# A change to a kernel

A Trainium2 kernel in Tile for eight cores. Each change is traced through the code before it is run; then its result is given, and at the end why.

## The inputs

From the reference program:

~~~python
D_MODEL = 1024
BATCH = 1
SEQ = 256
DEPTH = 1
GRID_W = 64
DA_HEADS = 4
DA_HEAD_DIM = 64
DA_V_DIM = 2 * DA_HEAD_DIM
DA_WIDTH = DA_HEADS * DA_V_DIM
Q_BLOCK = 128
ROPE_THETA = 10000.0
NA_HEADS = 8
NA_HEAD_DIM = 64
NA_WIDTH = NA_HEADS * NA_HEAD_DIM
NA_KH_MAX = 8
NA_KW = 16
N_BRANCHES = 2
IN_COLS = 3 * DA_WIDTH + 3 * NA_WIDTH + N_BRANCHES * D_MODEL
IN_SPLITS = (DA_WIDTH, 2 * DA_WIDTH, 3 * DA_WIDTH,
             3 * DA_WIDTH + NA_WIDTH, 3 * DA_WIDTH + 2 * NA_WIDTH,
             3 * DA_WIDTH + 3 * NA_WIDTH)
N_EXPERTS = 32
TOP_K = 4
D_EXPERT = 1024
SWIGLU_ALPHA = 1.702
SWIGLU_LIMIT = 7.0
MOE_BLOCK = 256
LN_EPS = 1e-5
RMS_EPS = 1e-5
DEEPNORM_ALPHA = (2 * DEPTH) ** 0.25
DEEPNORM_BETA = (8 * DEPTH) ** -0.25
kernel_name = "hybrid_diffattn_natten_moe_deepnorm"
~~~

The reference program's inputs, by name, type and shape, before any split over the cores:

~~~text
x: bfloat16 [1, 256, 1024]
w_in: bfloat16 [1, 1024, 5120]
b_in: bfloat16 [1, 5120]
lambda_q1: bfloat16 [1, 64]
lambda_k1: bfloat16 [1, 64]
lambda_q2: bfloat16 [1, 64]
lambda_k2: bfloat16 [1, 64]
subln_g: bfloat16 [1, 128]
rpb: bfloat16 [1, 8, 15, 31]
w_branch_da: bfloat16 [1, 512, 1024]
w_branch_na: bfloat16 [1, 512, 1024]
w_out: bfloat16 [1, 1024, 1024]
ln1_g: bfloat16 [1, 1024]
ln1_b: bfloat16 [1, 1024]
w_router: bfloat16 [1, 1024, 32]
b_router: bfloat16 [1, 32]
w_mlp1: bfloat16 [1, 32, 1024, 2048]
b_mlp1: bfloat16 [1, 32, 2048]
w_mlp2: bfloat16 [1, 32, 1024, 1024]
b_mlp2: bfloat16 [1, 32, 1024]
ln2_g: bfloat16 [1, 1024]
ln2_b: bfloat16 [1, 1024]
~~~

## The kernel

This version passes the check below. Parts that the changes do not touch are left out, as marked.

~~~python
import numpy as np
import concourse.bass as bass
from concourse import mybir
BF = mybir.dt.bfloat16
F32 = mybir.dt.float32
ALU = mybir.AluOpType
ACT = mybir.ActivationFunctionType
AX = mybir.AxisListType
ALL8 = ("core_a", "core_b", "hbm")
GROUPS = [list(range(8))]
ALPHA = float(2.0 ** 0.25)
LAM_INIT = 0.2
EPS = 1e-5
PIECES = ((0, 512), (512, 768), (768, 1024))
BIG = 512.0
def input_shard_spec():
    return {
        "rpb": (None, ALL8, None, None),
        "w_branch_da": (None, None, ALL8),
        "w_branch_na": (None, None, ALL8),
        "w_out": (None, None, ALL8),
        "w_mlp1": (None, ALL8, None, None),
        "b_mlp1": (None, ALL8, None),
        "w_mlp2": (None, ALL8, None, None),
        "b_mlp2": (None, ALL8, None),
    }
def _consts():
    import ml_dtypes
    P = 128
# ... lines 30 to 32 left out
    cos = np.tile(np.cos(ang), (4, 1))
    sin = np.tile(np.sin(ang), (4, 1))
# ... lines 35 to 39 left out
    mask = np.concatenate([np.tile(mask[m::2].reshape(32, 32, 2).transpose(0, 2, 1).reshape(32, 64)[::-1], (4, 1)) for m in range(2)], axis=1)
    parts = dict(cos=cos, sin=sin, mask=mask)
    offs, o = {}, 0
    for n, a in parts.items():
        offs[n] = (o, o + a.shape[1])
        o += a.shape[1]
    return np.concatenate(list(parts.values()), axis=1).astype(ml_dtypes.bfloat16), offs
def kernel(tc, ins, outs):
    nc = tc.nc
    out = outs[0]
    P = 128
    const_np, offs = _consts()
    const_dram = nc.inline_tensor(const_np, name="kconst")
    ps_ = nc.sync.partition_id()
    pa_ = nc.scalar.partition_id()
    pv_ = nc.vector.partition_id()
    pv4 = nc.snap(pv_ * 4, engines=[mybir.EngineType.DVE])
    pv128 = nc.snap(pv_ * 128, engines=[mybir.EngineType.DVE])
    pp_ = nc.gpsimd.partition_id()
    import contextlib
    with contextlib.ExitStack() as stack:
        cp = stack.enter_context(tc.sbuf_pool(name="cp", bufs=1))
        w1p = stack.enter_context(tc.sbuf_pool(name="w1p", bufs=1))
        w2p = stack.enter_context(tc.sbuf_pool(name="w2p", bufs=1))
        ap_ = stack.enter_context(tc.sbuf_pool(name="ap", bufs=1))
        tp = stack.enter_context(tc.sbuf_pool(name="tp", bufs=10))
        sp = stack.enter_context(tc.sbuf_pool(name="sp", bufs=2))
        psp = stack.enter_context(tc.psum_pool(name="psp", bufs=8))
        def psum(dt=F32, name="ps"):
            n = 512 if dt == F32 else 1024
            return psp.tile([P, n], dt, name=name, tag="ps")
        def order_after(d, first, reason):
            tc.add_manual_dep(d.ins, first.ins.name, mybir.DependencyInfo(mybir.DependencyClass.NoSync, mybir.DependencyReason.DATA), reason=reason)
            return d
        x_sb = cp.tile([P, 2, 1024], BF, name="x_sb", tag="tA")
        x = ins["x"]
        nc.sync.dma_start(out=x_sb[:], in_=x[0].rearrange("(p c) d -> p c d", c=2))
        const = cp.tile([P, const_np.shape[1]], BF, name="const")
        ident = cp.tile([P, 128], BF, name="ident")
        iof = cp.tile([P, 128], BF, name="iof")
        dif = cp.tile([P, 128], F32, name="dif")
        nc.gpsimd.iota(dif[:], pattern=[[-1, 128]], base=0, channel_multiplier=1, allow_small_or_imprecise_dtypes=True)
        dfl = cp.tile([P, 128], F32, name="dfl")
        nc.gpsimd.iota(dfl[:], pattern=[[-32, 4], [1, 32]], base=-31, channel_multiplier=1, allow_small_or_imprecise_dtypes=True)
        nc.gpsimd.iota(iof[:], pattern=[[1, 128]], base=0, channel_multiplier=0, allow_small_or_imprecise_dtypes=True)
        nc.vector.tensor_scalar(out=ident[:], in0=dif[:], scalar1=0.0, scalar2=None, op0=ALU.is_equal)
        perm = cp.tile([P, 128], BF, name="perm")
        dv = dif[:].rearrange("p (b h f) -> p b h f", b=2, h=2)
# ... lines 88 to 90 left out
        flip = cp.tile([P, 128], BF, name="flip")
        nc.vector.tensor_scalar(out=flip[:], in0=dfl[:], scalar1=0.0, scalar2=None, op0=ALU.is_equal)
        lst = cp.tile([P, 128], BF, name="lst")
        nc.vector.tensor_scalar(out=lst[:], in0=dif[:], scalar1=0.0, scalar2=None, op0=ALU.is_lt)
        bits = cp.tile([1, 4], F32, name="bits")
        for i in range(4):
            nc.vector.memset(bits[:, i:i + 1], float(1 << i))
        warm = cp.tile([1, 1], F32, name="warm")
        nc.vector.memset(warm[:], 0.0)
        nc.scalar.activation(warm[:], warm[:], ACT.Exp)
        def cst(n):
            a, b = offs[n]
            return const[:, a:b]
        w_in = ins["w_in"]
        wda = cp.tile([P, 8, 3, 128], BF, name="wda", tag="tB")
        wna = cp.tile([P, 8, 3, 64], BF, name="wna", tag="tE")
        wgt = cp.tile([P, 8, 2, 128], BF, name="wgt", tag="tC")
# ... lines 108 to 111 left out
        for s in range(3):
            nc.sync.dma_start(out=wda[:, :, s, :], in_=da_v[:, :, s, bass.ds(h_s, 1), :].rearrange("p j h c -> p j (h c)"))
        for s in range(3):
            nc.sync.dma_start(out=wna[:, :, s, :], in_=na_v[:, :, s, bass.ds(ps_, 1), :].rearrange("p j h c -> p j (h c)"))
        for s in range(2):
            nc.sync.dma_start(out=wgt[:, :, s, :], in_=g_v[:, :, s, bass.ds(ps_, 1), :].rearrange("p j h c -> p j (h c)"))
        b_in = ins["b_in"]
        h_a = pa_ // 2
        b40 = cp.tile([40, 128], BF, name="b40")
        nc.scalar.dma_start(out=b40[:], in_=b_in[0].rearrange("(h c) -> h c", c=128))
        b80 = cp.tile([80, 64], BF, name="b80")
        nc.scalar.dma_start(out=b80[:], in_=b_in[0].rearrange("(h c) -> h c", c=64))
        bv = cp.tile([1, 192], BF, name="bv")
        nc.scalar.dma_start(out=bv[:, 0:128], in_=b_in[0, 1024:1536].rearrange("(h c) -> h c", c=128)[bass.ds(h_a, 1), :])
        nc.scalar.dma_start(out=bv[:, 128:192], in_=b_in[0, 2560:3072].rearrange("(h c) -> h c", c=64)[bass.ds(pa_, 1), :])
        nc.scalar.dma_start(out=const[:], in_=const_dram[:, :])
        rpb = ins["rpb"]
        toep = cp.tile([P, 4, 66], BF, name="toep")
        for r in range(4):
            src = bass.AP(tensor=rpb[0, 0, 0, 0:1].tensor, offset=(7 - r) * 31 + 14 - 62, ap=[[2, 32], [31, 4], [1, 65]])
            nc.scalar.dma_start(out=toep[32 * r:32 * r + 32, :, 0:65], in_=src)
        lamt = cp.tile([1, 4, 64], BF, name="lamt")
        for i, n in enumerate(["lambda_q1", "lambda_q2", "lambda_k1", "lambda_k2"]):
            nc.gpsimd.dma_start(out=lamt[:, i, :], in_=ins[n][0:1, :])
        subg = cp.tile([P, 1], BF, name="subg")
        nc.gpsimd.dma_start(out=subg[:], in_=ins["subln_g"][0, :].rearrange("(p o) -> p o", o=1))
        wbda = cp.tile([64, 4, 2, 128], BF, name="wbda")
        nc.sync.dma_start(out=wbda[:], in_=ins["w_branch_da"][0].rearrange("(h q s) c -> q h s c", q=64, s=2))
        wbna = cp.tile([P, 4, 128], BF, name="wbna")
        nc.sync.dma_start(out=wbna[:], in_=ins["w_branch_na"][0].rearrange("(p s) c -> p s c", s=4))
        wo = cp.tile([P, 8, 128], BF, name="wo")
        nc.sync.dma_start(out=wo[:], in_=ins["w_out"][0].rearrange("(p s) c -> p s c", s=8))
        wr = cp.tile([P, 8, 32], BF, name="wr")
        nc.gpsimd.dma_start(out=wr[:], in_=ins["w_router"][0].rearrange("(j p) c -> p j c", p=P))
        gb = cp.tile([16, 128], BF, name="gb")
        nc.gpsimd.dma_start(out=gb[0:8, :], in_=ins["ln1_g"][0].rearrange("(j p) -> j p", p=P))
        nc.gpsimd.dma_start(out=gb[8:16, :], in_=ins["ln1_b"][0].rearrange("(j p) -> j p", p=P))
        brt = cp.tile([P, 32], BF, name="brt")
        nc.gpsimd.dma_start(out=brt[:], in_=bass_bcast(ins["b_router"][0:1, :], P))
        b1 = cp.tile([4, 2048], BF, name="b1")
        nc.gpsimd.dma_start(out=b1[:], in_=ins["b_mlp1"][0])
        b2 = cp.tile([4, 1024], BF, name="b2")
        nc.gpsimd.dma_start(out=b2[:], in_=ins["b_mlp2"][0])
        g2s = cp.tile([4, 2, 256], BF, name="g2s")
        for i, n in enumerate(["ln2_g", "ln2_b"]):
            nc.gpsimd.dma_start(out=g2s[:, i, :], in_=ins[n][0].rearrange("(q f) -> q f", q=4))
        W1, W2 = ins["w_mlp1"], ins["w_mlp2"]
        NW1, NW2 = 19, 8
        w1b = [w1p.tile([P, 2048], BF, name=f"w1b{i}") for i in range(NW1)]
        w2b = [w2p.tile([P, 2, 1024], BF, name=f"w2b{i}") for i in range(NW2)]
        w1o = [[], [], [], []]
        w2o = [[], [], [], []]
        for e in range(4):
            for j in range(8):
                if e * 8 + j < NW1:
                    w1o[e] += [(1, e, j, 0, 1024), (1, e, j, 1024, 2048)]
                else:
                    w1o[e] += [(1, e, j, 0, 2048)]
            if e == 2:
                w2o[e] += [(2, e, i, 0, 1024) for i in range(4)]
            elif e < 2:
                w2o[e] += [(2, e, i, h, h + 512) for i in range(4) for h in (0, 512)]
            else:
                w2o[e] += [(2, e, i, a, b) for a, b in PIECES for i in range(4)]
        order = w1o[0] + w2o[0] + w1o[1] + w2o[1] + w1o[2] + w1o[3] + w2o[2] + w2o[3]
        early = 48 + 2 * (NW1 - 16)
        def slot_of(l):
            return (1, (l[1] * 8 + l[2]) % NW1) if l[0] == 1 else (2, (l[1] * 4 + l[2]) % NW2)
        def w1t(e, j):
            return w1b[(e * 8 + j) % NW1]
        def w2t(e, m):
            return w2b[(e * 4 + m // 2) % NW2][:, m % 2]
        def load(k, e, j, a, b):
            if k == 1:
                return nc.sync.dma_start(out=w1t(e, j)[:, a:b], in_=W1[0, e, j * P:(j + 1) * P, a:b])
            return nc.sync.dma_start(
                out=w2b[(e * 4 + j) % NW2][:, :, a:b],
                in_=W2[0, e, j * 2 * P:(j + 1) * 2 * P, a:b].rearrange("(m p) c -> p m c", p=P))
        flow = []
        for l in order[:early]:
# ... lines 192 to 194 left out
            back, i = size, len(flow) - 2
            while i >= 0 and back + flow[i][1] <= 5:
                back += flow[i][1]
                i -= 1
            if i >= 0:
                tc.add_manual_dep(d.ins, flow[i][0].ins.name, mybir.DependencyInfo(mybir.DependencyClass.Sync, mybir.DependencyReason.DATA), reason="bounded queue")
        ones = cp.tile([P, 128], BF, name="ones")
        nc.vector.memset(ones[:], 1.0)
        epsr = cp.tile([1, 132], F32, name="epsr")
# ... lines 204 to 206 left out
        nhalf = cp.tile([P, 2], F32, name="nhalf")
        nc.vector.memset(nhalf[:], -0.5)
        xT = cp.tile([P, 8, 256], BF, name="xT", tag="tD")
        for c in range(2):
            pt = psum(BF, "xtp")
            for j in range(8):
                nc.tensor.transpose(pt[:, j * 128:(j + 1) * 128], x_sb[:, c, j * 128:(j + 1) * 128], ident[:])
            v = pt[:].rearrange("p (j t) -> p j t", j=8)
            nc.vector.tensor_copy(xT[:, 0:4, c * P:(c + 1) * P], v[:, 0:4, :])
            nc.scalar.copy(xT[:, 4:8, c * P:(c + 1) * P], v[:, 4:8, :])
        xs = cp.tile([P, 256], F32, name="xs")
        xs_i = nc.vector.tensor_scalar(out=xs[:], in0=xT[:, bass.ds(pv_, 1), :].rearrange("p o t -> p (o t)"), scalar1=ALPHA, scalar2=None, op0=ALU.mult)
        pbt = psum(BF, "pbt")
        nc.tensor.transpose(pbt[:, 0:40], b40[:], ident[0:40, 0:40])
        nc.tensor.transpose(pbt[0:64, 64:144], b80[:], ident[0:80, 0:80])
        ball = cp.tile([P, 40], F32, name="ball")
        nc.vector.tensor_copy(ball[:], pbt[:, 0:40])
        ball64 = cp.tile([64, 80], F32, name="ball64")
        nc.vector.tensor_copy(ball64[:], pbt[0:64, 64:144])
        bcol = cp.tile([P, 6], F32, name="bcol")
# ... lines 227 to 233 left out
        bias_na = cp.tile([P, 2, 256], BF, name="bias_na")
# ... lines 235 to 245 left out
        qk = tp.tile([P, 2, 256], BF, name="qk", tag="t1k")
# ... lines 247 to 250 left out
        t1 = tp.tile([P, 2, 256], BF, name="t1", tag="t1k")
        nc.vector.tensor_tensor(out=t1[:], in0=qk[:], in1=cst("cos").unsqueeze(1).to_broadcast([P, 2, 256]), op=ALU.mult)
        t2 = tp.tile([P, 2, 256], BF, name="t2", tag="t1k")
        nc.vector.tensor_tensor(out=t2[:], in0=psr[:].rearrange("p (s t) -> p s t", s=2), in1=cst("sin").unsqueeze(1).to_broadcast([P, 2, 256]), op=ALU.mult)
        kr = tp.tile([P, 256], BF, name="kr", tag="t1k")
        nc.vector.tensor_tensor(out=kr[:], in0=t1[:, 1, :], in1=t2[:, 1, :], op=ALU.add)
        qr = tp.tile([P, 128], BF, name="qr", tag="t1k")
# ... lines 258 to 266 left out
        v_sb = cp.tile([P, 2, 192], BF, name="v_sb")
# ... lines 268 to 272 left out
        qn = cp.tile([64, 2, 256], BF, name="qn")
        nc.vector.tensor_scalar(out=qn[:, 0, :], in0=psn[0:64, 0:256], scalar1=bcol[0:64, 2:3], scalar2=0.125, op0=ALU.add, op1=ALU.mult)
        nc.scalar.activation(qn[:, 1, :], psn[0:64, 256:512], ACT.Identity, bias=bcol[0:64, 3:4])
        lprod = tp.tile([1, 2, 64], F32, name="lprod", tag="t1k")
        nc.vector.tensor_tensor(out=lprod[:], in0=lamt[:, 0:2, :], in1=lamt[:, 2:4, :], op=ALU.mult)
        lsum = cp.tile([1, 2], F32, name="lsum")
        nc.vector.tensor_reduce(out=lsum[:], in_=lprod[:], axis=AX.X, op=ALU.add)
        lexp = cp.tile([1, 2], F32, name="lexp")
        nc.scalar.activation(lexp[:], lsum[:], ACT.Exp)
        nlam1 = cp.tile([1, 1], F32, name="nlam1")
# ... lines 283 to 285 left out
        neglam = cp.tile([P, 1], F32, name="neglam")
        nc.vector.tensor_copy(neglam[:], plam[:, 0:1])
        sg02 = cp.tile([P, 1], F32, name="sg02")
        nc.vector.tensor_scalar(out=sg02[:], in0=subg[:], scalar1=(1.0 - LAM_INIT) * 128.0 ** 0.5, scalar2=None, op0=ALU.mult)
        ss = [psum(name="ss0"), psum(name="ss1")]
        mx = cp.tile([P, 2], F32, name="mx")
        nmx = cp.tile([P, 2], F32, name="nmx")
        sums = cp.tile([P, 2], F32, name="sums")
        pp = tp.tile([P, 2, 256], BF, name="pp", tag="t1k")
# ... lines 295 to 300 left out
        nmax = cp.tile([P, 2], F32, name="nmax")
        nneg = cp.tile([P, 2], F32, name="nneg")
        nsum = cp.tile([P, 2], F32, name="nsum")
        pn = tp.tile([P, 2, 256], BF, name="pn", tag="t1k")
# ... lines 305 to 316 left out
        bgh = cp.tile([P, 2], F32, name="bgh")
        nc.vector.tensor_scalar(out=bgh[:], in0=bcol[:, 4:6], scalar1=0.5, scalar2=None, op0=ALU.mult)
        gth = cp.tile([P, 2, 256], F32, name="gth")
        for s in range(2):
            nc.scalar.activation(gth[:, s, :], psg[:, s * 256:(s + 1) * 256], ACT.Tanh, bias=bgh[:, s:s + 1], scale=0.5)
        rs = cp.tile([P, 2], F32, name="rs")
        nc.vector.reciprocal(rs[:], sums[:])
        rl = cp.tile([P, 1], F32, name="rl")
        nc.vector.tensor_tensor(out=rl[:], in0=rs[:, 1:2], in1=neglam[:], op=ALU.mult)
        wa = tp.tile([P, 256], BF, name="wa", tag="t1k")
        nc.vector.tensor_scalar(out=wa[:], in0=pp[:, 0, :], scalar1=rs[:, 0:1], scalar2=None, op0=ALU.mult)
        ww = tp.tile([P, 256], BF, name="ww", tag="t1k")
        nc.vector.scalar_tensor_tensor(out=ww[:], in0=pp[:, 1, :], scalar=rl[:], in1=wa[:], op0=ALU.mult, op1=ALU.add)
        nrec = cp.tile([P, 2], F32, name="nrec")
        nc.vector.reciprocal(nrec[:], nsum[:])
        pnn = tp.tile([P, 2, 256], BF, name="pnn", tag="t1k")
# ... lines 333 to 335 left out
        for k in range(2):
            nc.tensor.transpose(pwt[:, k * 128:(k + 1) * 128], ww[:, k * 128:(k + 1) * 128], ident[:])
        wT = tp.tile([P, 2, 128], BF, name="wT", tag="t1k")
        nc.vector.tensor_copy(wT[:].rearrange("p k q -> p (k q)"), pwt[:, 0:256])
# ... lines 340 to 343 left out
        for k in range(2):
            for m in range(2):
                nc.tensor.transpose(pnt[:, k * 256 + m * 128:k * 256 + (m + 1) * 128], pnn[:, m, k * 128:(k + 1) * 128], ident[:])
        pT = tp.tile([P, 2, 256], BF, name="pT", tag="t1k")
        nc.vector.tensor_copy(pT[:].rearrange("p k q -> p (k q)"), pnt[:, 0:512])
# ... lines 349 to 351 left out
        nbT = tp.tile([64, 256], BF, name="nbT", tag="t1k")
        nc.scalar.copy(nbT[:], psnb[0:64, 0:256])
        sq = tp.tile([P, 128], F32, name="sq", tag="t1k")
        ssq = cp.tile([P, 1], F32, name="ssq")
        nc.scalar.activation(sq[:], pso[:, 0:128], ACT.Square, accum_out=ssq[:])
        rr = cp.tile([P, 1], F32, name="rr")
        msq = cp.tile([P, 1], F32, name="msq")
        nc.vector.tensor_scalar(out=msq[:], in0=ssq[:], scalar1=128.0 * EPS, scalar2=None, op0=ALU.add)
        nc.gpsimd.tensor_tensor(out=rr[:], in0=msq[:], in1=nhalf[:, 0:1], op=ALU.pow)
        oa = tp.tile([P, 128], BF, name="oa", tag="t1k")
        nc.vector.tensor_scalar(out=oa[:], in0=pso[:, 0:128], scalar1=rr[:], scalar2=None, op0=ALU.mult)
        pat = psum(BF, "pat")
        nc.tensor.transpose(pat[:, 0:128], oa[:], ident[:])
        aT = cp.tile([P, 128], BF, name="aT")
        nc.vector.tensor_scalar(out=aT[:], in0=pat[:, 0:128], scalar1=sg02[:], scalar2=None, op0=ALU.mult)
        aall = cp.tile([64, 2, 8, 128], BF, name="aall")
        nball = cp.tile([P, 4, 256], BF, name="nball", tag="tA")
        with tc.collective(replica_groups=GROUPS, shared_outs=[aall[:], nball[:]], sems=2) as cc:
            inc1 = cc.remote_dma_broadcast_einops(aall[:], aT[:], remote_sem=cc.sems[0], repeat="R (q s) f -> S q s R f", sizes=dict(s=2))
            inc2 = cc.remote_dma_broadcast_einops(nball[:], nbT[:], remote_sem=cc.sems[1], repeat="R (q s) f -> S (R q) s f", sizes=dict(s=4))
            cc.wait_inc(cc.sems[0], inc1, acquire=[aall[:]])
            cc.wait_inc(cc.sems[1], inc2, acquire=[nball[:]])
        late = {}
        def consts_late():
            pgb = psum(BF, "pgb")
            nc.tensor.transpose(pgb[:, 0:16], gb[:], ident[0:16, 0:16])
            gbc = cp.tile([P, 2, 8], F32, name="gbc")
            nc.vector.tensor_copy(gbc[:].rearrange("p a j -> p (a j)"), pgb[:, 0:16])
            gw = cp.tile([P, 8, 2, 32], BF, name="gw")
# ... lines 381 to 385 left out
            cgb = cp.tile([P, 2, 32], F32, name="cgb")
            nc.vector.tensor_copy(cgb[:, 0, :], pcg[:, 0:32])
            nc.vector.tensor_tensor(out=cgb[:, 1, :], in0=pcg[:, 32:64], in1=brt[:], op=ALU.add)
            gws = cp.tile([P, 32], F32, name="gws")
            nc.vector.tensor_copy(gws[:], gw[:, bass.ds(pv_, 1), 0, :].rearrange("p o k -> p (o k)"))
            blk4 = cp.tile([P, 32], F32, name="blk4")
            order_after(nc.vector.tensor_reduce(out=blk4[:], in_=ident[:].rearrange("p (b k) -> p b k", k=4), axis=AX.X, op=ALU.add), mg_i, "after the merge")
            bdf = cp.tile([P, 128], F32, name="bdf")
            nc.vector.tensor_scalar(out=bdf[:].rearrange("p (b k) -> p b k", k=4), in0=blk4[:].unsqueeze(2).to_broadcast([P, 32, 4]), scalar1=0.25, scalar2=None, op0=ALU.mult)
            sel = cp.tile([16, 2, 128], BF, name="sel")
            for i in range(2):
                order_after(nc.vector.tensor_copy(sel[:, i, :], ident[0:16, bass.ds(pv_ + 8 * i, 1)].to_broadcast([16, 128])), mg_i, "after the merge")
            sel4 = cp.tile([4, 128], BF, name="sel4")
            order_after(nc.vector.tensor_copy(sel4[:].rearrange("k (a q) -> k a q", q=4), ident[0:4, 0:4].unsqueeze(1).to_broadcast([4, 32, 4])), mg_i, "after the merge")
            pgs = psum(name="pgs")
            for i in range(2):
                nc.tensor.matmul(pgs[:, i * 128:(i + 1) * 128], sel[:, i, :], gb[:], start=True, stop=True)
            pg2 = psum(name="pg2")
            nc.tensor.matmul(pg2[:], sel4[:], g2s[:].rearrange("q i f -> q (i f)"), start=True, stop=True)
            gbsA = cp.tile([P, 2, 128], F32, name="gbsA")
            nc.vector.tensor_scalar(out=gbsA[:], in0=pgs[:, 0:256].rearrange("p (i f) -> p i f", i=2), scalar1=ALPHA, scalar2=None, op0=ALU.mult)
            g2 = cp.tile([P, 2, 256], BF, name="g2")
            nc.scalar.copy(g2[:].rearrange("p i f -> p (i f)"), pg2[:])
            oneh = cp.tile([4, 4, 128], BF, name="oneh")
            order_after(nc.vector.tensor_copy(oneh[:], ident[0:4, 0:4].unsqueeze(2).to_broadcast([4, 4, 128])), mg_i, "after the merge")
            late.update(gbc=gbc, cgb=cgb, gws=gws, bdf=bdf, oneh=oneh, gbsA=gbsA, g2=g2)
        psy = psum(name="psy")
        for h in range(4):
            for s in range(2):
                nc.tensor.matmul(psy[:, 0:256], wbda[:, h, s, :], aall[:, s, 2 * h:2 * h + 2, :].rearrange("p r t -> p (r t)"), start=(h == 0 and s == 0), stop=(h == 3 and s == 1))
        for s in range(4):
            nc.tensor.matmul(psy[:, 256:512], wbna[:, s, :], nball[:, s, :], start=(s == 0), stop=(s == 3))
        ma = tp.tile([P, 256], F32, name="ma", tag="t1k")
        nc.vector.scalar_tensor_tensor(out=ma[:], in0=gth[:, 0, :], scalar=1.0, in1=psy[:, 0:256], op0=ALU.add, op1=ALU.mult)
        mb_ = tp.tile([P, 256], F32, name="mb_", tag="t1k")
        nc.vector.scalar_tensor_tensor(out=mb_[:], in0=gth[:, 1, :], scalar=1.0, in1=psy[:, 256:512], op0=ALU.add, op1=ALU.mult)
        mg = tp.tile([P, 256], BF, name="mg", tag="t1k")
        mg_i = nc.vector.tensor_tensor(out=mg[:], in0=ma[:], in1=mb_[:], op=ALU.add)
        mall = cp.tile([P, 8, 256], BF, name="mall", tag="tB")
        with tc.collective(replica_groups=GROUPS, shared_outs=[mall[:]], sems=1) as cc:
            inc = cc.remote_dma_broadcast_einops(mall[:], mg[:], remote_sem=cc.sems[0], repeat="R (q s) f -> S (R q) s f", sizes=dict(s=8))
            consts_late()
            cc.wait_inc(cc.sems[0], inc, acquire=[mall[:]])
        gbc, cgb, gws, bdf, oneh, gbsA, g2 = (late[n] for n in ("gbc", "cgb", "gws", "bdf", "oneh", "gbsA", "g2"))
        psz = psum(name="psz")
        for j in range(8):
            nc.tensor.matmul(psz[:, 0:256], wo[:, j, :], mall[:, j, :], start=(j == 0), stop=(j == 7))
        zT = tp.tile([P, 256], F32, name="zT", tag="t1k")
        nc.vector.scalar_tensor_tensor(out=zT[:], in0=psz[:, 0:256], scalar=0.5, in1=xs[:], op0=ALU.mult, op1=ALU.add)
        zTb = tp.tile([P, 256], BF, name="zTb", tag="t1k")
        nc.scalar.copy(zTb[:], zT[:])
        psl = psum(name="psl")
        for c in range(2):
            nc.tensor.matmul(psl[:, c * 32:(c + 1) * 32], zT[:, c * P:(c + 1) * P], gws[:], start=True, stop=True)
        pzt = psum(BF, "pzt")
        for c in range(2):
            nc.tensor.transpose(pzt[:, c * 128:(c + 1) * 128], zTb[:, c * P:(c + 1) * P], ident[:])
        zb = cp.tile([P, 2, 128], BF, name="zb")
        nc.scalar.copy(zb[:].rearrange("p c k -> p (c k)"), pzt[:, 0:256])
        stl = cp.tile([P, 2, 38], F32, name="stl")
        nc.vector.tensor_copy(stl[:, :, 0:32], psl[:, 0:64].rearrange("p (c k) -> p c k", c=2))
        for c in range(2):
            nc.vector.bn_stats(out=stl[:, c, 32:38], in_=pzt[:, c * 128:(c + 1) * 128])
        stall = cp.tile([P, 8, 76], F32, name="stall", tag="tE")
        zall = cp.tile([P, 8, 256], BF, name="zall", tag="tA")
        with tc.collective(replica_groups=GROUPS, shared_outs=[stall[:], zall[:]], sems=2) as cc:
            inc1 = cc.remote_dma_broadcast_einops(stall[:], stl[:].rearrange("p c k -> p (c k)"), remote_sem=cc.sems[0], repeat="R p f -> S p R f")
            inc2 = cc.remote_dma_broadcast_einops(zall[:], zb[:].rearrange("p c k -> p (c k)"), remote_sem=cc.sems[1], repeat="R p f -> S p R f")
            cc.wait_inc(cc.sems[0], inc1, acquire=[stall[:]])
            cc.wait_inc(cc.sems[1], inc2, acquire=[zall[:]])
        mv = cp.tile([P, 2, 2], F32, name="mv")
        st6 = tp.tile([P, 2, 48], F32, name="st6", tag="t1k")
        nc.vector.tensor_copy(st6[:].rearrange("p c (r k) -> p c r k", k=6), stall[:].rearrange("p r (c k) -> p c r k", c=2)[:, :, :, 32:38])
        for c in range(2):
            nc.vector.bn_aggr(out=mv[:, c, :], in_=st6[:, c, :])
        rstd = cp.tile([P, 2], F32, name="rstd")
        vare = cp.tile([P, 2], F32, name="vare")
        nc.vector.tensor_scalar(out=vare[:], in0=mv[:, :, 1], scalar1=EPS, scalar2=None, op0=ALU.add)
        nc.gpsimd.tensor_tensor(out=rstd[:], in0=vare[:], in1=nhalf[:], op=ALU.pow)
        nmu = cp.tile([P, 2], F32, name="nmu")
        nc.vector.tensor_scalar(out=nmu[:], in0=mv[:, :, 0], scalar1=-1.0, scalar2=None, op0=ALU.mult)
        nmr = cp.tile([P, 2], F32, name="nmr")
        nc.vector.tensor_tensor(out=nmr[:], in0=nmu[:], in1=rstd[:], op=ALU.mult)
        xh = cp.tile([P, 2, 8, 128], BF, name="xh", tag="tC")
        for c in range(2):
            nc.scalar.activation(xh[:, c], zall[:].rearrange("p r (c k) -> p c r k", c=2)[:, c], ACT.Identity, bias=nmr[:, c:c + 1], scale=rstd[:, c:c + 1])
        lraw = tp.tile([P, 2, 32], F32, name="lraw", tag="t1k")
        nc.vector.tensor_reduce(out=lraw[:], in_=stall[:].rearrange("p r (c k) -> p c k r", c=2)[:, :, 0:32, :], axis=AX.X, op=ALU.add)
        lg = tp.tile([P, 2, 32], F32, name="lg", tag="t1k")
        lg2 = cp.tile([P, 2, 32], F32, name="lg2")
        top8 = cp.tile([P, 2, 8], F32, name="top8")
        mk4 = cp.tile([P, 2, 4], BF, name="mk4")
# ... lines 478 to 485 left out
        nm4 = cp.tile([P, 2, 4], BF, name="nm4")
# ... lines 487 to 491 left out
        nc.tensor.matmul(ppos[:, 8:12], ones[:], mk4[:, 1, :], start=False, stop=False)
        nc.tensor.matmul(ppos[:, 0:8], ident[:], nm4[:].rearrange("p c e -> p (c e)"), start=False, stop=True)
        pos = cp.tile([P, 8], BF, name="pos")
        nc.vector.tensor_copy(pos[:], ppos[:, 0:8])
        S = cp.tile([P, 2, 4, 128], BF, name="S")
        def select(p):
            nc.vector.tensor_tensor(
                out=S[:].rearrange("p c e s -> p (c e) s"),
                in0=iof[:].unsqueeze(1).to_broadcast([P, 8, 128]),
                in1=p[:].unsqueeze(2).to_broadcast([P, 8, 128]),
                op=ALU.is_equal,
            )
        select(pos)
        cnt4 = cp.tile([1, 4], F32, name="cnt4")
        nc.vector.tensor_copy(cnt4[:], ppos[0:1, 8:12])
        cs = cp.tile([1, 4], F32, name="cs")
        big = cp.tile([1, 4], F32, name="big")
# ... lines 509 to 511 left out
        flag = cp.tile([1, 1], mybir.dt.int32, name="flag")
        nc.vector.tensor_tensor(out=flag[:], in0=cs[:, 0:1], in1=cs[:, 2:3], op=ALU.max)
        xg = cp.tile([P, 8, 4, 128], BF, name="xg", tag="tB")
        def gather():
            for j in range(8):
                pxg = psum(name="pxg")
                for c in range(2):
                    nc.tensor.matmul(pxg[:], xh[:, c, j, :], S[:, c].rearrange("p e s -> p (e s)"), start=(c == 0), stop=(c == 1))
                dst = xg[:, j].rearrange("p e s -> p (e s)")
                if j % 2 == 0:
                    nc.vector.tensor_scalar(out=dst, in0=pxg[:], scalar1=gbc[:, 0, j:j + 1], scalar2=gbc[:, 1, j:j + 1], op0=ALU.mult, op1=ALU.add)
                else:
                    nc.scalar.activation(dst, pxg[:], ACT.Identity, bias=gbc[:, 1, j:j + 1], scale=gbc[:, 0, j:j + 1])
        gather()
        gt4 = cp.tile([P, 2, 4], BF, name="gt4")
        g4T = cp.tile([4, 256], BF, name="g4T")
        xres = cp.tile([P, 2, 1024], BF, name="xres", tag="tD")
        def gating():
            ntop = cp.tile([P, 2], F32, name="ntop")
            nc.vector.tensor_scalar(out=ntop[:], in0=top8[:, :, 0], scalar1=-1.0, scalar2=None, op0=ALU.mult)
            ex = ap_.tile([P, 2, 32], F32, name="ex", tag="ex")
            gu = ap_.tile([P, 2, 32], F32, name="gu", tag="gu")
            gsum = cp.tile([P, 2], F32, name="gsum")
# ... lines 535 to 537 left out
            grec = cp.tile([P, 2], F32, name="grec")
            nc.vector.reciprocal(grec[:], gsum[:])
            for c in range(2):
                nc.vector.tensor_scalar(out=gt4[:, c, :], in0=gu[:, c, bass.ds(pv4, 4)], scalar1=grec[:, c:c + 1], scalar2=None, op0=ALU.mult)
            nc.gpsimd.memset(xres[:], 0.0)
            xsl = ap_.tile([P, 2, 128], F32, name="xsl", tag="xsl")
            for c in range(2):
                nc.vector.tensor_scalar(out=xsl[:, c, :], in0=zb[:, c, :], scalar1=nmu[:, c:c + 1], scalar2=rstd[:, c:c + 1], op0=ALU.add, op1=ALU.mult)
            nc.vector.tensor_tensor(out=xsl[:], in0=xsl[:], in1=gbsA[:, 0, :].unsqueeze(1).to_broadcast([P, 2, 128]), op=ALU.mult)
            nc.vector.tensor_tensor(out=xres[:, :, bass.ds(pv128, 128)], in0=xsl[:], in1=gbsA[:, 1, :].unsqueeze(1).to_broadcast([P, 2, 128]), op=ALU.add)
            pg4 = psum(BF, "pg4")
            for c in range(2):
                nc.tensor.transpose(pg4[0:4, c * 128:(c + 1) * 128], gt4[:, c, :], ident[:])
            nc.scalar.copy(g4T[:], pg4[0:4, 0:256])
        gating()
        SG = cp.tile([P, 2, 4, 128], BF, name="SG")
        def gate_select():
            nc.vector.tensor_tensor(
                out=SG[:].rearrange("p c e s -> p (c e) s"),
                in0=S[:].rearrange("p c e s -> p (c e) s"),
                in1=gt4[:].rearrange("p c e -> p (c e)").unsqueeze(2).to_broadcast([P, 8, 128]),
                op=ALU.mult,
            )
        gate_select()
        part = cp.tile([P, 2, 1024], BF, name="part")
        def moe(caps, base):
            blocks, place = [], {}
            for e in range(4):
                if blocks and caps[e] == 64 and blocks[-1] == [e - 1] and caps[e - 1] == 64:
                    blocks[-1].append(e)
                else:
                    blocks.append([e])
                place[e] = len(blocks) - 1, 64 * (len(blocks[-1]) - 1)
            rows = [sum(caps[e] for e in b) for b in blocks]
            held = {}
            todo = list(order)
            for l in todo[:early]:
                held[slot_of(l)] = l[:3]
                if base:
                    load(*l)
            todo = todo[early:]
            done = set()
            chain = []
            def refill(k, e):
                done.update((k, e, j) for j in range(8))
                while todo:
                    l = todo[0]
                    slot = slot_of(l)
                    if held[slot] not in done and held[slot] != l[:3]:
                        return
                    held[slot] = l[:3]
                    d = load(*todo.pop(0))
                    if chain:
                        tc.add_manual_dep(d.ins, chain[-1].ins.name, mybir.DependencyInfo(mybir.DependencyClass.NoSync, mybir.DependencyReason.DATA), reason="stream order")
                    chain.append(d)
            if base:
                pb = cp.tile([P, 8], BF, name="pb")
                nc.vector.tensor_scalar(out=pb[:], in0=pos[:], scalar1=-float(base), scalar2=None, op0=ALU.add)
                select(pb)
                gather()
                gate_select()
            SGT = ap_.tile([P, 4, 256], BF, name="SGT", tag="SGT")
            ysb = ap_.tile([P, 4, 1024], BF, name="ysb", tag="ysb")
            acc = part if base else xres
            pouts, hps, actT, ybs = {}, {}, {}, {}
            def gated():
                for b, es in enumerate(blocks):
                    psg_ = psum(BF, "psg_")
                    for e in es:
                        p0 = place[e][1]
                        for c in range(2):
                            nc.tensor.transpose(psg_[p0:p0 + caps[e], c * 128:(c + 1) * 128], SG[:, c, e, 0:caps[e]], ident[:])
                    nc.scalar.copy(SGT[0:rows[b], b, :], psg_[0:rows[b], 0:256])
            regions = [(0, 0, 512, 0, 0), (1, 0, 512, 1, 0)]
            regions += [(c, a, b, k, c * 256) for k, (a, b) in ((2, PIECES[1]), (3, PIECES[2])) for c in range(2)]
            opened = set()
            def into(k, o, n, lhsT, rhs, last=False):
                mm = nc.tensor.matmul(pouts[k][:, o:o + n], lhsT, rhs, start=k not in opened, stop=last)
                opened.add(k)
                return mm
            def out_start():
                for k in range(4):
                    pouts[k] = psum(name="po")
                for c, a, b, k, o in regions:
                    if k == 0:
                        into(k, o, b - a, ident[:], acc[:, c, a:b])
                    if not base:
                        into(k, o, b - a, g4T[:, c * 128:(c + 1) * 128], b2[:, a:b])
            def out_add(blk, piece=None, after=None):
                rs = [r for r in regions if piece is None or PIECES[piece] == (r[1], r[2])]
                for n, (c, a, b, k, o) in enumerate(rs):
                    last = piece is not None and (k < 2 or c == 1)
                    mm = into(k, o, b - a, SGT[0:rows[blk], blk, c * 128:(c + 1) * 128], ysb[0:rows[blk], blk, a:b], last)
                    if after is not None and n == 0:
                        tc.add_manual_dep(mm.ins, after.ins.name, mybir.DependencyInfo(mybir.DependencyClass.NoSync, mybir.DependencyReason.DATA), reason="last products first")
            def last_mm(i, ms):
                a, b = PIECES[i]
                C, p0 = caps[3], place[3][1]
                if i not in ybs:
                    ybs[i] = psum(name="yb")
                for m in ms:
                    mm = nc.tensor.matmul(ybs[i][p0:p0 + C, 0:b - a], actT[3][:, m, 0:C], w2t(3, m)[:, a:b], start=(m == 0), stop=(m == 7))
                return mm
            def last_out(i):
                a, b = PIECES[i]
                C = caps[3]
                blk, p0 = place[3]
                nc.scalar.mul(ysb[p0:p0 + C, blk, a:b], ybs[i][p0:p0 + C, 0:b - a], 0.5)
            def last_add(i, after=None):
                out_add(place[3][0], i, after)
                if i == 0:
                    nc.scalar.copy(part[:, 0, 0:512], pouts[0][:])
                    nc.vector.tensor_tensor(out=part[:, 1, 0:512], in0=pouts[1][:], in1=acc[:, 1, 0:512], op=ALU.add)
                else:
                    a, b = PIECES[i]
                    nc.vector.tensor_tensor(out=part[:, :, a:b], in0=pouts[1 + i][:].rearrange("p (c f) -> p c f", c=2), in1=acc[:, :, a:b], op=ALU.add)
            def mlp1_mm(e, j, m, gl):
                C = caps[e]
                mb = 256 // C
                o = ((m % mb) * 2 + gl) * C
                dst = hps[e][m // mb][:, o:o + C]
                if j < 0:
                    lhs = b1[:].rearrange("e (i t) -> e t i", t=2)[:, gl, m * 128:(m + 1) * 128]
                    nc.tensor.matmul(dst, lhs, oneh[:, e, 0:C], start=(m % mb == 0 and gl == 0), stop=False)
                else:
                    lhs = w1t(e, j)[:].rearrange("p (i t) -> p t i", t=2)[:, gl, m * 128:(m + 1) * 128]
                    nc.tensor.matmul(dst, lhs, xg[:, j, e, 0:C], start=False, stop=(j == 7 and m % mb == mb - 1 and gl == 1))
            def mlp1a(e):
                actT[e] = sp.tile([P, 8, 128], BF, name="actT", tag="actT")
                hps[e] = [psum(name="hp") for _ in range(8 * caps[e] // 256)]
                for j in range(-1, 4):
                    for m in range(8):
                        for gl in range(2):
                            mlp1_mm(e, j, m, gl)
            def mlp1b(e):
                C = caps[e]
                mb = 256 // C
                for b in range(8 // mb):
# ... lines 676 to 682 left out
                    gl = sp.tile([P, mb, C], BF, name="gl", tag="gl")
                    nc.vector.tensor_scalar(out=gl[:], in0=hv[:, 0], scalar1=7.0, scalar2=None, op0=ALU.min)
                    th = sp.tile([P, mb, C], BF, name="th", tag="th")
                    nc.scalar.activation(th[:], gl[:], ACT.Tanh, scale=0.851)
                    ln = sp.tile([P, mb, C], BF, name="ln", tag="ln")
                    nc.vector.tensor_scalar(out=ln[:], in0=hv[:, 1], scalar1=7.0, scalar2=-7.0, op0=ALU.min, op1=ALU.max)
                    tt = sp.tile([P, mb, C], BF, name="tt", tag="tt")
                    nc.vector.scalar_tensor_tensor(out=tt[:], in0=th[:], scalar=1.0, in1=gl[:], op0=ALU.add, op1=ALU.mult)
                    nc.vector.scalar_tensor_tensor(out=actT[e][:, mb * b:mb * (b + 1), 0:C], in0=ln[:], scalar=1.0, in1=tt[:], op0=ALU.add, op1=ALU.mult)
            def mlp2_mm(e, hf, ms):
                C = caps[e]
                blk, p0 = place[e]
                if e not in ybs:
                    ybs[e] = [psum(name="yb") for _ in range(2)]
                for m in ms:
                    nc.tensor.matmul(ybs[e][hf][p0:p0 + C, :], actT[e][:, m, 0:C], w2t(e, m)[:, hf * 512:(hf + 1) * 512], start=(m == 0), stop=(m == 7))
            def mlp2_out(e, hf):
                C = caps[e]
                blk, p0 = place[e]
                src, dst = ybs[e][hf][p0:p0 + C, :], ysb[p0:p0 + C, blk, hf * 512:(hf + 1) * 512]
                if hf == 0:
                    nc.scalar.mul(dst, src, 0.5)
                else:
                    nc.vector.tensor_scalar(out=dst, in0=src, scalar1=0.5, scalar2=None, op0=ALU.mult)
            def mlp2(e):
                for m in range(8):
                    for hf in range(2):
                        mlp2_mm(e, hf, (m,))
                for hf in range(2):
                    mlp2_out(e, hf)
                refill(2, e)
# ... lines 714 to 730 left out
            ybs.clear()
            last_mm(0, range(8))
            last_out(0)
            last_mm(1, range(4))
            last_add(0)
            last_mm(1, range(4, 8))
            last_out(1)
            tail = last_mm(2, range(8))
            last_add(1, tail)
            last_out(2)
            last_add(2)
            refill(2, 3)
        which = nc.values_load(flag[0:1, 0:1], min_val=0, max_val=16)
        for arm in tc.Switch(which, 17):
            if arm < 16:
                moe([128 if arm >> e & 1 else 64 for e in range(4)], 0)
            else:
                moe([128] * 4, 0)
                moe([128] * 4, 128)
        yr = cp.tile([P, 8, 256], BF, name="yr", tag="tC")
        with tc.collective(replica_groups=GROUPS, shared_outs=[yr[:]], sems=1) as cc:
            inc = cc.remote_dma_broadcast_einops(
                yr[:], part[:], remote_sem=cc.sems[0],
                rearrange="R (S a) c (q f) -> S (a c q) R f", sizes=dict(a=16, q=4))
            cc.wait_inc(cc.sems[0], inc, acquire=[yr[:]])
        py = psum(name="py")
        for r in range(8):
            nc.tensor.matmul(py[:, 0:256], ident[:], yr[:, r, :], start=(r == 0), stop=(r == 7))
        st2 = cp.tile([P, 6], F32, name="st2")
        nc.vector.bn_stats(out=st2[:], in_=py[:, 0:256])
        stm = cp.tile([P, 2], F32, name="stm")
        nc.vector.bn_aggr(out=stm[:], in_=st2[:])
        nc.vector.scalar_tensor_tensor(out=stm[:, 1:2], in0=stm[:, 0:1], scalar=stm[:, 0:1], in1=stm[:, 1:2], op0=ALU.mult, op1=ALU.add)
        pst = psum(name="pst")
        nc.tensor.matmul(pst[:, 0:2], epsr[:, 0:128], epsr[:, 128:130], start=True, stop=False)
        nc.tensor.matmul(pst[:, 0:2], bdf[:], stm[:], start=False, stop=True)
        mv2 = cp.tile([P, 2], F32, name="mv2")
        nc.vector.tensor_copy(mv2[:], pst[:, 0:2])
        ve2 = cp.tile([P, 1], F32, name="ve2")
        nmu2 = cp.tile([P, 1], F32, name="nmu2")
        nc.vector.tensor_scalar(out=nmu2[:], in0=pst[:, 0:1], scalar1=-1.0, scalar2=None, op0=ALU.mult)
        vi = nc.vector.scalar_tensor_tensor(out=ve2[:], in0=mv2[:, 0:1], scalar=nmu2[:], in1=mv2[:, 1:2], op0=ALU.mult, op1=ALU.add)
        rs2 = cp.tile([P, 1], F32, name="rs2")
        nc.gpsimd.tensor_tensor(out=rs2[:], in0=ve2[:], in1=nhalf[:, 0:1], op=ALU.pow)
        o2 = tp.tile([P, 256], F32, name="o2", tag="t1k")
        oi = nc.vector.scalar_tensor_tensor(out=o2[:], in0=py[:, 0:256], scalar=mv2[:, 0:1], in1=g2[:, 0, :], op0=ALU.subtract, op1=ALU.mult)
        tc.add_manual_dep(oi.ins, vi.ins.name, mybir.DependencyInfo(mybir.DependencyClass.NoSync, mybir.DependencyReason.DATA), reason="variance first")
        o3 = tp.tile([P, 256], BF, name="o3", tag="t1k")
        nc.vector.scalar_tensor_tensor(out=o3[:], in0=o2[:], scalar=rs2[:], in1=g2[:, 1, :], op0=ALU.mult, op1=ALU.add)
        oall = cp.tile([P, 8, 256], BF, name="oall", tag="tD")
        ov = out[0].rearrange("(r h t) (q f) -> h (t q) r f", r=8, h=2, q=4)
        with tc.collective(replica_groups=GROUPS, shared_outs=[oall[:]], sems=2) as cc:
            incs = [cc.remote_dma_broadcast_einops(oall[64 * h:64 * h + 64], o3[64 * h:64 * h + 64, :], remote_sem=cc.sems[h], repeat="R p f -> S p R f") for h in range(2)]
            for h in range(2):
                cc.wait_inc(cc.sems[h], incs[h], acquire=[oall[64 * h:64 * h + 64]])
        for h in range(2):
            (nc.sync if h == 0 else nc.scalar).dma_start(out=ov[h], in_=oall[64 * h:64 * h + 64])
def bass_bcast(ap, n):
    return ap.to_broadcast([n, ap.shape[1]])
~~~

## The check

Each version is built for the chip and then run in the instruction-level simulator with its race detector on. The run must end, and the outputs must be finite and agree with the reference within bounds. A version can fail by a data race, a semaphore race, a deadlock, NaN or inf, wrong values, a read of memory that it has not written, or a refusal by the build. The simulator fills memory that was never written with NaN and refuses most reads of bytes that still belong to an earlier tile. Tile gives a tile its slot at its first write; tiles of one tag take their slots in the order in which the code first writes them, while other ready work may be reordered; a deadlock over slots is found when the kernel is built.

## Change 1, to the kernel above

~~~diff
--- before.py
+++ after.py
@@ -154,7 +154,7 @@
         nc.gpsimd.dma_start(out=b2[:], in_=ins["b_mlp2"][0])
         g2s = cp.tile([4, 2, 256], BF, name="g2s")
         for i, n in enumerate(["ln2_g", "ln2_b"]):
-            nc.gpsimd.dma_start(out=g2s[:, i, :], in_=ins[n][0].rearrange("(q f) -> q f", q=4))
+            nc.gpsimd.dma_start(out=g2s[:, i, :].rearrange("q (h f) -> q h f", h=2), in_=ins[n][0].rearrange("(h q f) -> q h f", h=2, q=4))
         W1, W2 = ins["w_mlp1"], ins["w_mlp2"]
         NW1, NW2 = 19, 8
         w1b = [w1p.tile([P, 2048], BF, name=f"w1b{i}") for i in range(NW1)]
@@ -559,7 +559,11 @@
                 op=ALU.mult,
             )
         gate_select()
-        part = cp.tile([P, 2, 1024], BF, name="part")
+        parts = [cp.tile([P, 2, 512], BF, name="part") for _ in range(2)]
+        def partv(c, a, b):
+            return parts[a // 512][:, c, a % 512:a % 512 + b - a]
+        def xresv(c, a, b):
+            return xres[:, c, a:b]
         def moe(caps, base):
             blocks, place = [], {}
             for e in range(4):
@@ -598,7 +602,7 @@
                 gate_select()
             SGT = ap_.tile([P, 4, 256], BF, name="SGT", tag="SGT")
             ysb = ap_.tile([P, 4, 1024], BF, name="ysb", tag="ysb")
-            acc = part if base else xres
+            acc = partv if base else xresv
             pouts, hps, actT, ybs = {}, {}, {}, {}
             def gated():
                 for b, es in enumerate(blocks):
@@ -619,8 +623,8 @@
                 for k in range(4):
                     pouts[k] = psum(name="po")
                 for c, a, b, k, o in regions:
-                    if k == 0:
-                        into(k, o, b - a, ident[:], acc[:, c, a:b])
+                    if k == 0 or k > 1 and c == 1:
+                        into(k, o, b - a, ident[:], acc(c, a, b))
                     if not base:
                         into(k, o, b - a, g4T[:, c * 128:(c + 1) * 128], b2[:, a:b])
             def out_add(blk, piece=None, after=None):
@@ -645,12 +649,13 @@
                 nc.scalar.mul(ysb[p0:p0 + C, blk, a:b], ybs[i][p0:p0 + C, 0:b - a], 0.5)
             def last_add(i, after=None):
                 out_add(place[3][0], i, after)
+                a, b = PIECES[i]
                 if i == 0:
-                    nc.scalar.copy(part[:, 0, 0:512], pouts[0][:])
-                    nc.vector.tensor_tensor(out=part[:, 1, 0:512], in0=pouts[1][:], in1=acc[:, 1, 0:512], op=ALU.add)
+                    nc.scalar.copy(partv(0, a, b), pouts[0][:])
+                    nc.vector.tensor_tensor(out=partv(1, a, b), in0=pouts[1][:], in1=acc(1, a, b), op=ALU.add)
                 else:
-                    a, b = PIECES[i]
-                    nc.vector.tensor_tensor(out=part[:, :, a:b], in0=pouts[1 + i][:].rearrange("p (c f) -> p c f", c=2), in1=acc[:, :, a:b], op=ALU.add)
+                    nc.vector.tensor_tensor(out=partv(0, a, b), in0=pouts[1 + i][:, 0:256], in1=acc(0, a, b), op=ALU.add)
+                    nc.scalar.copy(partv(1, a, b), pouts[1 + i][:, 256:512])
             def mlp1_mm(e, j, m, gl):
                 C = caps[e]
                 mb = 256 // C
@@ -747,19 +752,22 @@
             else:
                 moe([128] * 4, 0)
                 moe([128] * 4, 128)
-        yr = cp.tile([P, 8, 256], BF, name="yr", tag="tC")
-        with tc.collective(replica_groups=GROUPS, shared_outs=[yr[:]], sems=1) as cc:
-            inc = cc.remote_dma_broadcast_einops(
-                yr[:], part[:], remote_sem=cc.sems[0],
-                rearrange="R (S a) c (q f) -> S (a c q) R f", sizes=dict(a=16, q=4))
-            cc.wait_inc(cc.sems[0], inc, acquire=[yr[:]])
+        yr = cp.tile([P, 2, 8, 128], BF, name="yr", tag="tC")
         py = psum(name="py")
-        for r in range(8):
-            nc.tensor.matmul(py[:, 0:256], ident[:], yr[:, r, :], start=(r == 0), stop=(r == 7))
-        st2 = cp.tile([P, 6], F32, name="st2")
-        nc.vector.bn_stats(out=st2[:], in_=py[:, 0:256])
+        st2 = cp.tile([P, 2, 6], F32, name="st2")
+        with tc.collective(replica_groups=GROUPS, shared_outs=[yr[:]], sems=2) as cc:
+            incs = [cc.remote_dma_broadcast_einops(
+                yr[:, h], parts[h][:], remote_sem=cc.sems[h],
+                rearrange="R (S a) c (q f) -> S (a c q) R f", sizes=dict(a=16, q=4)) for h in range(2)]
+            for h in range(2):
+                cc.wait_inc(cc.sems[h], incs[h], acquire=[yr[:, h]])
+        for h in range(2):
+            o = py[:, h * 128:(h + 1) * 128]
+            for r in range(8):
+                nc.tensor.matmul(o, ident[:], yr[:, h, r, :], start=(r == 0), stop=(r == 7))
+            nc.vector.bn_stats(out=st2[:, h, :], in_=o)
         stm = cp.tile([P, 2], F32, name="stm")
-        nc.vector.bn_aggr(out=stm[:], in_=st2[:])
+        nc.vector.bn_aggr(out=stm[:], in_=st2[:].rearrange("p h k -> p (h k)"))
         nc.vector.scalar_tensor_tensor(out=stm[:, 1:2], in0=stm[:, 0:1], scalar=stm[:, 0:1], in1=stm[:, 1:2], op0=ALU.mult, op1=ALU.add)
         pst = psum(name="pst")
         nc.tensor.matmul(pst[:, 0:2], epsr[:, 0:128], epsr[:, 128:130], start=True, stop=False)
@@ -775,15 +783,16 @@
         o2 = tp.tile([P, 256], F32, name="o2", tag="t1k")
         oi = nc.vector.scalar_tensor_tensor(out=o2[:], in0=py[:, 0:256], scalar=mv2[:, 0:1], in1=g2[:, 0, :], op0=ALU.subtract, op1=ALU.mult)
         tc.add_manual_dep(oi.ins, vi.ins.name, mybir.DependencyInfo(mybir.DependencyClass.NoSync, mybir.DependencyReason.DATA), reason="variance first")
-        o3 = tp.tile([P, 256], BF, name="o3", tag="t1k")
-        nc.vector.scalar_tensor_tensor(out=o3[:], in0=o2[:], scalar=rs2[:], in1=g2[:, 1, :], op0=ALU.mult, op1=ALU.add)
-        oall = cp.tile([P, 8, 256], BF, name="oall", tag="tD")
-        ov = out[0].rearrange("(r h t) (q f) -> h (t q) r f", r=8, h=2, q=4)
+        o3 = tp.tile([P, 2, 128], BF, name="o3", tag="t1k")
+        for h in range(2):
+            nc.vector.scalar_tensor_tensor(out=o3[:, h, :], in0=o2[:, h * 128:(h + 1) * 128], scalar=rs2[:], in1=g2[:, 1, h * 128:(h + 1) * 128], op0=ALU.mult, op1=ALU.add)
+        oall = cp.tile([P, 2, 8, 128], BF, name="oall", tag="tD")
+        ov = out[0].rearrange("(p v) (h g) -> h p v g", v=2, h=2)
         with tc.collective(replica_groups=GROUPS, shared_outs=[oall[:]], sems=2) as cc:
-            incs = [cc.remote_dma_broadcast_einops(oall[64 * h:64 * h + 64], o3[64 * h:64 * h + 64, :], remote_sem=cc.sems[h], repeat="R p f -> S p R f") for h in range(2)]
+            incs = [cc.remote_dma_broadcast_einops(oall[:, h], o3[:, h, :], remote_sem=cc.sems[h], repeat="R (u w) f -> S (R u) w f", sizes=dict(w=8)) for h in range(2)]
             for h in range(2):
-                cc.wait_inc(cc.sems[h], incs[h], acquire=[oall[64 * h:64 * h + 64]])
+                cc.wait_inc(cc.sems[h], incs[h], acquire=[oall[:, h]])
         for h in range(2):
-            (nc.sync if h == 0 else nc.scalar).dma_start(out=ov[h], in_=oall[64 * h:64 * h + 64])
+            (nc.sync if h == 0 else nc.scalar).dma_start(out=ov[h], in_=oall[:, h].rearrange("p (v q) f -> p v (q f)", v=2))
 def bass_bcast(ap, n):
     return ap.to_broadcast([n, ap.shape[1]])
~~~

### Trace

1. Hunks in the diff's order.
   - `g2s` load: 4 partitions, free axis now split (h=2, f=128); DRAM index split (h q f).
   - `part` [P,2,1024] becomes `parts`, a list of two [P,2,512] tiles in `cp`, with accessors `partv` and `xresv`.
   - `acc` becomes a function.
   - `out_start`: the identity product of `acc` is now also issued for k=2 and k=3 at c=1 (columns 256:512 of those banks).
   - `last_add`: the k=2,3 output splits into VectorE (columns 0:256) and ScalarE (256:512).
   - Reduction: `yr` becomes [P,2,8,128] on tag `tC`; two sends, two semaphores; `py` in two halves; `st2` holds two statistics records.
   - Output: `o3` [P,2,128], `oall` [P,2,8,128] on tag `tD`, new regrouping and a new `ov`.

2. `g2s`. The source `"(h q f) -> q h f"` with h=2, q=4 leaves f=128 over 1024, so `g2s[q, i, h*128+f]` holds channel h*512+q*128+f. `sel4` copies row p%4 to partition p, so `g2[p, i, h*128+f]` holds channel h*512+(p%4)*128+f. Step 5 must give `py` the same layout.

3. Accessors. `partv(c, 0, 512)` is `parts[0][:, c, 0:512]`. `partv(c, 512, 768)` is `parts[1][:, c, 0:256]`. `partv(c, 768, 1024)` has a%512=256, giving `parts[1][:, c, 256:512]`. Every piece stays inside one tile, and all 2x512 columns of each tile are written by the end of `last_add(2)`. The indices are right.

4. PSUM opening order. Does the added identity product break a partial sum?
   - Base 0, k=2: the first instruction is the b2 product for c=0 with start, columns 0:256. It clears the bank's bits and sets those columns. The identity product for c=1 follows without start at 256:512; the bits there are clear, so it overwrites. The b2 product for c=1 then adds.
   - Base 128, k=2: the identity product at c=1 opens the bank with start. The later c=0 products find clear bits at 0:256, overwrite once and then add.
   - The residual is counted once: c=1 gets it from the product and is only copied out; c=0 gets it from `tensor_tensor`. For k=0 and k=1 nothing changes.
   - VectorE and ScalarE now read one bank, `pouts[1 + i]`. The Trainium skill's PSUM page makes simultaneous reads of one bank and quadrant by two engines an error. Both reads are of one tile, whose same-bank accesses by different engines Tile puts in order. This closes.
   - In the base-128 pass, `tensor_tensor` reads and writes the same bytes of `partv(0, a, b)` elementwise at equal addresses, as before.

5. Reduction layout. `parts[h][:]` is [128, 2, 512]; `"R (S a) c (q f) -> S (a c q) R f"` with a=16, q=4 gives S=8 and f=128. Receiver partition a*8+c*4+q, slot R, fits `yr[:, h]` of [128, 8, 128]. `py` column h*128+f at partition p is therefore channel h*512+(p%4)*128+f, matching step 2. Each half has its own semaphore and its own `acquire`.
   - `py` half 1 starts with start in the same bank and clears the bits of half 0. Half 0 has already had its eighth product, and bits rather than data are cleared, so the data remains for `bn_stats` and `o2`.
   - `bn_aggr` takes 12 numbers, two records of six over 128 elements each; the earlier `st6` use takes eight such records. Equal counts make the row statistics right, and `bdf` averages groups of four partitions, which are still the q of one token.

6. Output layout. `o3` partition p = a*8+c*4+q, so `"R (u w) f -> S (R u) w f"` with w=8 has u=a and w=c*4+q. Partition R*16+a receives [8,128]. The final view `"p (v q) f -> p v (q f)"` gives v=c. The input was loaded with token 2p+c, and `ov` is `"(p v) (h g) -> h p v g"`, token 2p+v, column h*512+q*128+f. This agrees. `yr` and `oall` each take 2*8*128*2 = 4096 bytes per partition, as before.

7. Slots of `parts`: do the two tiles have two slots? The line is `parts = [cp.tile([P, 2, 512], BF, name="part") for _ in range(2)]`, and the pool is `cp = stack.enter_context(tc.sbuf_pool(name="cp", bufs=1))`. No `tag` is given. Without `tag=` or `offset=`, a tile's tag defaults to its name, and tiles of one tag share that tag's `bufs` slots, here the pool's. Both tiles carry `name="part"`; even if the tag came from the assigned variable, it would be one for both. So two tiles share one slot of 2048 bytes.
   - The kernel's other list of long-lived tiles in single-buffer pools names each one separately: `name=f"w1b{i}"` and `name=f"w2b{i}"`. The repeated `name="hp"`, `"po"` and `"yb"` go through `psum`, with tag `ps` and eight buffers. `parts` has neither arrangement.

8. Can the slot be handed over in time? First trip, arm 0 of the switch: `last_add(0)` makes the first write of `parts[0]`, at `nc.scalar.copy(partv(0, a, b), pouts[0][:])`, and takes the slot. `last_add(1)` makes the first write of `parts[1]`, at `partv(0, 512, 768)`, and needs the slot.
   - The slot becomes free only after every accessor of `parts[0]`. One accessor is the send `parts[h][:]` with h=0 in the reduction collective, after the switch.
   - That send stands behind the whole switch, whose arm contains the waiting write, and an arm is scheduled as a unit. The write waits for the send, and the send waits for the arm.
   - Could the collective be moved ahead? Its send of `parts[0]` needs what the arm writes, and the arm, with the waiting write in it, is scheduled as a unit, so no reordering helps. In the last arm, the base-128 pass reads `parts[0]` again as `acc`, adding more late readers.
   - The cycle does not depend on data or timing.

9. Overlapping bytes as an alternative finding: a stale or overwritten read would need the second tile to get the slot while the first is alive. Allocation waits for the release instead, so the cycle comes before any such read.

10. Weighing. Layouts, accumulation and semaphores of the new halves close in steps 2 to 6. The one fault is certain on every schedule: two simultaneously live tiles named `part` in a one-buffer pool. The forecast is a slot deadlock, found when the kernel is built, at the first write of the second `part` tile.

Verdict before the run: it deadlocks (chance of passing: 5 in 100).

### Result

The version deadlocked.

~~~text
concourse.bass_interp.DeadlockException: Deadlock detected!
Tile part_757 (needed by I-1590, InstTensorTensor from kernel.py::657) is waiting for a slot of tag 'part' (without tag= or offset=, a tile's tag is its name) of pool 'cp' (bufs=1); all of that tag's slots are held by part_756.
If the tiles on a line above must be live at the same time, raise bufs= for their tag or give some of them another tag.
Core 0, ins I-1591, InstTensorCopy from kernel.py::658 deadlocked waiting for instruction I-1590, InstTensorTensor from kernel.py::657 to complete in instruction I-1591
Core 0, ins I-1596, InstTensorCopy from kernel.py::658 deadlocked waiting for instruction I-1595, InstTensorTensor from kernel.py::657 to complete in instruction I-1596
Core 0, ins I-17006, BassTileRelease from test.py::544 deadlocked waiting for instruction I-1590, InstTensorTensor from kernel.py::657 to complete in instruction I-17006
Core 0, ins I-17006, BassTileRelease from test.py::544 deadlocked waiting for instruction I-1591, InstTensorCopy from kernel.py::658 to complete in instruction I-17006
Core 0, ins I-17007, BassTileRelease from test.py::544 deadlocked waiting for instruction I-1596, InstTensorCopy from kernel.py::658 to complete in instruction I-17007
Core 0, ins I-17007, BassTileRelease from test.py::544 deadlocked waiting for instruction I-1595, InstTensorTensor from kernel.py::657 to complete in instruction I-17007
Core 0 deadlocked waiting for tile slot part_757 (space=SB, bytes=262144, tag=Some("part_cp_111")) in instruction I-1590
Core 0 deadlocked waiting for tile slot part_757 (space=SB, bytes=262144, tag=Some("part_cp_111")) in instruction I-1595
~~~

## Trying a fix

Steps 7 and 8 of the trace already found this fault. The message's `part_757`, needed by I-1590, the `InstTensorTensor` at kernel.py::657, is the second tile of `parts`; `part_756` is the first and holds the only slot of tag 'part' in pool 'cp' (bufs=1). Each tile needs its own tag.

~~~diff
--- before.py
+++ after.py
@@ -560,5 +560,5 @@
             )
         gate_select()
-        parts = [cp.tile([P, 2, 512], BF, name="part") for _ in range(2)]
+        parts = [cp.tile([P, 2, 512], BF, name=f"part{i}") for i in range(2)]
         def partv(c, a, b):
             return parts[a // 512][:, c, a % 512:a % 512 + b - a]
~~~

With the names `part0` and `part1` the two tiles have different tags, so the first write of the second half waits for no release. Two slots of 2048 bytes per partition equal the old `part` of 4096, so the space for it is unchanged. The remaining risk is a fault hidden by the deadlock, in the two sends on separate semaphores, the halves of `py`, or the new output view; the layouts recount correctly, so a pass is likely. Chance of passing: 85 in 100.

The patched version passed the check.

The patched version passed, which confirms that the shared tag was the fault and that the deadlock hid no second one the check can find; it was not run on a chip. The patch cures the fault: both tiles live at once, in the space of the old `part`. It adds no ordering and gives up nothing of the change. The run tested the other hunks only together, so none is proven alone.

## Why change 1 failed

The rule, stated by the message itself, is that a tile without `tag=` or `offset=` takes its name as its tag, and tiles of one tag share that tag's `bufs` slots. Tiles that must be live together need a slot each. Before the change there was one `part` tile, written inside the switch and sent after it, so the single slot of `cp` was enough.

On a chip. The build stops while the instructions are being ordered, so no program exists and nothing reaches a chip.

The trace in hindsight. Step 7 decided the case: equal names, no `tag`, `bufs=1`. Step 8 named the waiting write, the `tensor_tensor` into the second tile in `last_add(1)`, and the message bears it out.

Step 7's hedge about the assigned variable is settled: the message gives the name as the tag. Its 2048-byte slot agrees with the message's 262144 bytes over 128 partitions.

Steps 2 to 6 concern lines that the failing version never ran. The patched version keeps those lines, so its pass supports them within the simulator.

To carry over. When one tile is split into several that live together and are not placed by `offset=`, check that each has its own tag, meaning its own name where no `tag` is given, or that the `bufs` of their shared tag covers them all.
